# A change to a kernel

A Trainium2 kernel in raw Bass. Each change is traced through the code before it is run; then its result is given, and at the end why.

## The inputs

From the reference program:

~~~python
D_MODEL = 1024
BATCH = 1
SEQ = 256
DEPTH = 1
MIX_WIDTH = D_MODEL
HEAD_DIM = 64
ATTN_WIDTH = MIX_WIDTH // 2
N_Q_HEADS = ATTN_WIDTH // HEAD_DIM
N_KV_HEADS = 2
KV_GROUP = N_Q_HEADS // N_KV_HEADS
KV_WIDTH = N_KV_HEADS * HEAD_DIM
WINDOW = 128
ATTN_BLOCK = 128
LRU_WIDTH = MIX_WIDTH - ATTN_WIDTH
LRU_BLOCKS = 8
LRU_BLOCK_W = LRU_WIDTH // LRU_BLOCKS
CONV_WIDTH = 4
LRU_C = 8.0
IN_SPLITS = [ATTN_WIDTH, ATTN_WIDTH + KV_WIDTH, ATTN_WIDTH + 2 * KV_WIDTH, ATTN_WIDTH + 2 * KV_WIDTH + LRU_WIDTH]
IN_COLS = ATTN_WIDTH + 2 * KV_WIDTH + 2 * LRU_WIDTH
N_EXPERTS = 32
TOP_K = 4
D_EXPERT = D_MODEL
SWIGLU_LIMIT = 7.0
SWIGLU_ALPHA = 1.702
MOE_BLOCK = 256
EPS = 1e-6
DEPTH_2 = 2
GRID_W = 64
ROPE_THETA = 10000.0
Q_BLOCK = 128
MLA_HEADS = 8
MLA_Q_LORA = 256
MLA_KV_LORA = 128
MLA_NOPE = 64
MLA_ROPE = 32
MLA_V = 64
MLA_QK = MLA_NOPE + MLA_ROPE
GQA_HEADS = 8
GQA_KV_HEADS = 2
GQA_HEAD_DIM = 64
POOL_WINDOWS = (2, 4, 8, 16)
POOL_GROUPS = 4
POOL_GROUP = 128
CONV_W = 3
def setup_inputs(seed=0):
    out = dict(first_inputs(seed))
    for name, value in second_inputs(seed + 1).items():
        if name != "x":
            out[name + "_2"] = value
    return out
def setup_inputs(seed=0):
    import zlib
    import numpy as np
    out = dict(_drawn_inputs(seed))
    spreads = {}
    factors = {'b_rg_a': 8.0,
     'b_rg_x': 8.0,
     'sinks': 8.0,
     'b_router': 3.63,
     'b_gu': 6.686,
     'b_down': 8.0,
     'mla_q_norm_g_2': 6.686,
     'mla_q_head_g_2': 7.095,
     'mla_k_head_g_2': 6.75,
     'gqa_q_head_g_2': 8.0,
     'gqa_k_head_g_2': 8.0,
     'ffn_conv_b_2': 5.591}
    for name, (base, spread) in spreads.items():
        noise = np.random.default_rng([zlib.crc32(name.encode()), seed]).standard_normal(out[name].shape)
        drawn = base * np.exp(spread * noise) if base else spread * noise
        out[name] = __import__('jax').numpy.asarray(drawn.astype(out[name].dtype))
    for name, factor in factors.items():
        out[name] = (out[name] * factor).astype(out[name].dtype)
    return out
~~~

## The kernel

This version passes the check below. Parts that the changes do not touch are left out, as marked.

~~~python
from contextlib import ExitStack
import numpy as np
import concourse.bass as bass
from concourse import mybir
F32 = mybir.dt.float32
F32R = mybir.dt.float32r
I32 = mybir.dt.int32
U32 = mybir.dt.uint32
ALU = mybir.AluOpType
ACT = mybir.ActivationFunctionType
AX = mybir.AxisListType
P = 128
T = 256
TT = T // P
D = 1024
DT = D // P
EPS = 1e-6
HD = 64
NH = 8
NE = 32
# ... lines 21 to 28 left out
FEW = 64
FEWER = 32
LIMIT, ALPHA = 7.0, 1.702
RING = 24576
LRING = 10240
MRING = 16384
NI, NG, NB, NW = 4, 16, 6, 26
BR = (2, 1, 0)
FIRST = ("w_gq1", "w_po0", "w_gkv", "w_po1")
HEAP = 21600
# ... lines 39 to 44 stand in the diff
ROUNDS = 4
CLASSES = ((64, 1), (96, 2), (160, 3), (256, 4))
class Signal:
    def __init__(self, sem, per=0):
        self.sem, self.per = sem, per
    def at(self, count, run=None):
        return count if run is None else run * self.per + count
# ... lines 52 to 67 left out
        self.drain, self.prior, last = [], [], {}
# ... lines 69 to 83 left out
        self.at, self.over = {}, {}
# ... lines 85 to 157 left out
    at, off = {}, 0
    for k, v in parts.items():
        at[k] = (off, v.shape[1])
        off += v.shape[1]
    return np.concatenate(list(parts.values()), 1).astype(np.float32), at
VEC1 = {"b_ada": 48, "c": 8, "g_mix": 8, "conv_w": 16, "conv_b": 4, "b_rg_a": 4, "b_rg_x": 4, "lam": 4,
        "g_attn": 4, "g_lru": 4, "g_ffn": 8, "g_final": 8, "sinks": 8, "b_router": 32, "b_gu": NE * 16}
# ... lines 165 to 167 left out
    at, off = {}, 0
    for k, n in table.items():
        at[k] = (off, n)
        off += n
    return at, off
def build(nc, dram, out, stop=None):
    ctx = ExitStack()
    CAT = dram["const_at"]
    V1, V1N = columns(VEC1)
    V2, V2N = columns(VEC2)
    CN = dram["consts"].shape[1]
    def sb(name, shape, dt=F32):
        return ctx.enter_context(nc.sbuf_tensor(name, shape, dt))
    def signal(name, per=0):
        return Signal(ctx.enter_context(nc.semaphore(name)), per)
    with ctx:
        xT = sb("xT", [P, DT, T])
        consts = sb("consts_sb", [P, CN])
        vec1 = sb("vec1", [P, V1N])
        vec2_all = sb("vec2_all", [P, NL, V2N])
        vec2 = sb("vec2", [P, V2N])
        counts_i = sb("counts_i", [1, NE + 1], I32)
        with nc.sbuf_tensor("ring", [P, RING], F32) as ring, nc.sbuf_tensor("heap", [P, HEAP], F32) as heap:
            pass
        sb("layer_ring", [P, LRING])
        h_hi, h_lo = sb("h_hi", [P, DT, T], F32R), sb("h_lo", [P, DT, T], F32R)
        w_hi, w_lo = sb("w_hi", [P, 2, UNIT], F32R), sb("w_lo", [P, 2, UNIT], F32R)
        f_hi, f_lo = sb("f_hi", [P, FT, T], F32R), sb("f_lo", [P, FT, T], F32R)
        sb("between", [P, 16384 - LRING])
        bias_pair = sb("bias_pair", [P, 2, 512], F32R)
        bias_sel = sb("bias_sel", [P, 2, FEW], F32R)
        psum = [ctx.enter_context(nc.psum_tensor(f"bank{b}", [P, 512], F32))[:, :] for b in range(8)]
        def const(name, n=None):
            o, w = CAT[name]
            return consts[:, o:o + (n or w)]
        def v1(name, i=None):
# ... lines 204 to 208 left out
        class Carve:
            def __init__(self, spare=False):
                self.areas = [[heap, 0, HEAP]] + ([[ring, LRING + 2 * DT * T + 4 * UNIT, RING]] if spare else [])
            def __call__(self, *shape):
                n = int(np.prod(shape))
                for a in self.areas:
                    if a[1] + n <= a[2]:
                        ap = a[0][:, a[1]:a[1] + n]
                        a[1] += n
                        break
                else:
                    raise ValueError(f"no room for {shape}")
                if len(shape) == 2:
                    return ap.rearrange("p (a b) -> p a b", a=shape[0])
                if len(shape) == 3:
                    return ap.rearrange("p (a b c) -> p a b c", a=shape[0], b=shape[1])
                return ap
# ... lines 226 to 228 left out
        mix_cols = {"w_xr": 512, "w_xg": 512, "w_kv": 384, "w_q": 512, "wo_l": D, "wo_a": D}
# ... lines 230 to 235 left out
        EXPERT = [(f"gu{q}", 4 * D) for q in range(GU)] + [(f"dn{j}", 2 * D) for j in range(4)]
        exp_stream = Stream(EXPERT, RING)
# ... lines 238 to 243 left out
        lay_stream = Stream(layer, LRING, again=True)
        LAY_LAST = {"w_lat": "ckv", "w_gq0": "gq0", "w_gkv": "gk",
                    "w_uq": "uq3", "w_ukv": "uv1", "pool_w": "pl1", "up0": "up1"}
        def piece(stream, name, a, b=None):
            o = stream.at[name]
            ap = ring[:, o:o + stream.size[name]]
            return ap.rearrange("p (k n) -> p k n", k=a) if b is None else \
                ap.rearrange("p (k g n) -> p k g n", k=a, g=b)
# ... lines 252 to 255 left out
        exp_in = {n: signal(f"in_{n}", 16) for n, _ in EXPERT}
# ... lines 257 to 260 left out
        bias_sent, bias_in = signal("bias_sent"), signal("bias_in")
        bias_rows = nc.dram_tensor("bias_rows", (NE, 2 * D), F32, kind="Internal").ap()
        take = Carve()
        hT = take(DT, T)
        sq = take(DT, T)
# ... lines 266 to 279 stand in the diff
        w_rg = take(2 * 4, 64)
        small = take(64)
        probs = take(NH, 384)
        pT = take(2, 384)
# ... lines 284 to 300 stand in the diff
            + [("kd", "act"), ("v", "act"), ("q0", "act")] + [(f"s{h}", "dve") for h in range(4)] \
            + [("ssl", "dve"), ("q1", "act")] + [(f"s{h}", "dve") for h in range(4, NH)]
        MIXFILLS = Fills(first + [("pt0", "act", 0), ("pt1", "act", 1), ("o0", "act", 2), ("pt2", "act", 0), ("pt3", "act", 1),
                                  ("ad1", "act", 3), ("o1", "act", 2), ("pt4", "act", 0), ("pt5", "act", 1), ("at1", "dve", 3),
# ... lines 305 to 325 left out
        chosen_ready, gate_ready, slots_ready = signal("chosen_ready"), signal("gate_ready"), signal("slots_ready")
        h2T = hT
        htok = sq.rearrange("p a b -> p (a b)").rearrange("p (a b) -> p a b", a=TT)
        take_e = Carve()
# ... lines 330 to 347 stand in the diff
                                    router[:, :, 128:161])
        gate_of = router[:, :, 96:129]
# ... lines 350 to 355 stand in the diff
        up_full, up_taken = signal("up_full", R), signal("up_taken", R)
        g_ready, sig_ready, hid_ready = signal("g_ready", 2 * R), signal("sig_ready", 2 * R), signal("hid_ready", 2 * R)
        hidT_full, hidT_ready = signal("hidT_full", 2 * R), signal("hidT_ready", 2 * R)
        sg_full, sg_ready = signal("sg_full", R), signal("sg_ready", R)
        y_full, y_ready = signal("y_full", R), signal("y_ready", R)
        combined = signal("combined", R)
        pick_ready, pickg_ready = signal("pick_ready", 1), signal("pickg_ready", 1)
        bias_split, bias_ready, sel_ready = signal("bias_split"), signal("bias_ready"), signal("sel_ready", 1)
# ... lines 364 to 368 left out
        take = Carve(spare=True)
        L = {}
        tail = Carve()
        tail.areas[0][1] = HEAP - 3 * DT * T - 64
        assert tail.areas[0][1] >= SPLIT - (RING - LRING)
        take.areas[0][2] = tail.areas[0][1]
        L["sq"], L["rs"], L["mk"] = tail(NH, T), tail(NH, T), tail(NH, T)
        L["stat"], L["rq"] = tail(3, 8), tail(2, 2 * NH)
        xgain = L["mk"]
        xg2_end = SPLIT - (RING - LRING)
        xgain2 = heap[:, xg2_end - DT * T:xg2_end].rearrange("p (a b) -> p a b", a=DT)
# ... lines 380 to 383 left out
        L["cq"], L["ckv"], L["krope"] = take(2, T), take(T), take(T)
        L["gq"], L["gk"], L["gv"] = take(4, T), take(2, T), take(TT, P)
        L["pool"] = take(4, T + 2 * PAD)
        L["sumA"], L["sumB"] = take(T + 2 * PAD), take(T + 2 * PAD)
        L["mq"], L["mv"] = take(NH, T), take(TT, 512)
        L["gates"] = take(24, T)
        turned_at = [take(4, T) for _ in range(3)][0:2]
# ... lines 391 to 394 left out
        L["pT"] = L["sq"].rearrange("p a b -> p (a b)").rearrange("p (a b) -> p a b", a=4)
# ... lines 396 to 433 left out
        S = {name: signal(f"l_{name}", per) for name, per in {
            "vecs": 1, "sq1": 4, "var1": 1, "std1": 2, "xg": 2 * DT, "h1": 7, "lsq": 1, "lvar": 1, "lstd": 1, "lat": 1,
            "gsq": 1, "gvar": 1, "gstd": 1, "gn": 1, "rope_g": 1, "qvar": 1, "qstd": 1,
            "ksq": 1, "kvar": 2, "kstd": 1, "kn": 1, "rope_m": 3, "krope": 1, "mixed": 1,
            "nmax": 2 * NH, "fold": 2, "pnorm": 2 * NH, "merged": 4, "sq2": 4, "var2": 1, "std2": 1,
            "h2": 2, "vals": FT, "conv": FT, "silu": FT, "ffact": FT,
# ... lines 440 to 483 left out
        def by_count(eng, e, expert):
            n = eng.value_load(counts_i[0:1, bass.ds(e, 1)], min_val=0, max_val=T)
            def among(classes):
# ... lines 487 to 490 left out
                with eng.If(n <= most):
# ... lines 492 to 497 left out
        def _(sp):
            def last_of(name):
                sp.wait_ge(mix_full.sem, MIXFILLS.full(name))
            w_in = dram["w_in"].rearrange("(k p) n -> p k n", p=P)
            w_ada = dram["w_ada"].rearrange("(k p) n -> p k n", p=P)
            w_out = dram["w_out"].rearrange("(k p) n -> p k n", p=P)
            def load_ada(r, c):
                sp.dma_start(ada(r, c), w_ada[:, c, ADA * r:ADA * (r + 1)]).then_inc(ada_in[c].sem, 16)
            sp.dma_start(vec1[:, :], dram["vec1"]).then_inc(vec1_in.sem, 16)
            sp.dma_start(consts[:, 0:2 * P], dram["consts"][:, 0:2 * P]).then_inc(vec1_in.sem, 16)
            sp.dma_start(xT[:, :, :], dram["xT"].rearrange("(k p) t -> p k t", p=P)).then_inc(x_in.sem, 16)
# ... lines 509 to 512 left out
            for g, w in enumerate(("w_rg_a", "w_rg_x")):
                sp.dma_start(w_rg[:, 4 * g:4 * g + 4, :],
                             dram[w].rearrange("(t b) i j -> (b i) t j", b=2)).then_inc(rg_in.sem, 16)
# ... lines 516 to 524 left out
            sp.dma_start(consts[:, 2 * P:], dram["consts"][:, 2 * P:]).then_inc(late_in.sem, 16)
# ... lines 526 to 528 left out
            last_of("ad0")
            for name, k in (("wo_l", 4), ("wo_a", 0)):
                sp.dma_start(mix_piece(name), w_out[:, k:k + 4, :]).then_inc(mix_in[name].sem, 16)
            sp.dma_start(w_route, dram["w_router"].rearrange("(k p) n -> p k n", p=P)).then_inc(route_in.sem, 16)
            sp.dma_start(vec2_all[:, :, :], dram["vec2"]).then_inc(route_in.sem, 16)
            sp.dma_start(b_down, dram["b_down"]).then_inc(route_in.sem, 16)
            for c in range(DT):
                last_of("xr1" if c < 2 else "xg1" if c < 4 else "v" if c == 4 else "q1")
                load_ada(1, c)
            for c in range(DT):
                if c < DT - 1:
                    sp.wait_ge(ada_used.sem, DT - 1 + c + 1)
                else:
                    last_of("ad1")
                load_ada(2, c)
            sp.wait_ge(bias_sent.sem, 16)
            sp.wait_ge(merged_ready.sem, 1)
# ... lines 546 to 554 stand in the diff
                    if name.startswith("gu"):
                        sp.dma_start(piece(exp_stream, name, 1)[:, 0, :], gu[:, j, :]).then_inc(exp_in[name].sem, 16)
                    else:
                        sp.dma_start(piece(exp_stream, name, 1)[:, 0, :], dn[:, j // 2, j % 2, :]).then_inc(exp_in[name].sem, 16)
            def after_mixer(name):
                lo = exp_stream.at[name]
                return mix_full.sem, MIXFILLS.full("mo3" if mix_at["wo_l"] <= lo < MRING else "ad2")
# ... lines 562 to 575 stand in the diff
                sp.wait_ge(out_stored.sem, 16)
                return
            lay_names = [n for n, _ in layer]
            def load_layer(l, names, before):
                w_in2 = dram["w_in_2"][l].rearrange("(k p) n -> p k n", p=P)
                w_out2 = dram["w_out_2"][l].rearrange("(k p) n -> p k n", p=P)
                w_up = dram["ffn_w_up_2"][l].rearrange("(k p) (g n) -> p k g n", p=P, g=2)
                w_down = dram["ffn_w_down_2"][l].rearrange("(k p) n -> p k n", p=P)
                for name in names:
# ... lines 585 to 590 left out
                    elif before is None:
                        j = (lay_stream.at[name] + w - 1) // exp_stream.size["gu0"]
                        if j < GU - 1:
                            sp.wait_ge(gu_used.sem, gu_used.at(j + 1, NE - 1))
                        else:
                            sp.wait_ge(up_full.sem, up_full.at(R, NE - 1))
# ... lines 597 to 602 left out
                    if name == "w_lat":
                        sp.dma_start(piece(lay_stream, name, 8), w_in2[:, :, 0:416]).then_inc(here, 16)
                    elif name.startswith("w_gq"):
                        c = 416 + 256 * int(name[4])
                        sp.dma_start(piece(lay_stream, name, 8), w_in2[:, :, c:c + 256]).then_inc(here, 16)
                    elif name == "w_gkv":
                        dst = piece(lay_stream, name, 8)
# ... lines 610 to 615 left out
                    elif name.startswith("w_po"):
                        c = 1184 + 256 * int(name[4])
                        sp.dma_start(piece(lay_stream, name, 8), w_in2[:, :, c:c + 256]).then_inc(here, 16)
                    elif name == "w_uq":
                        sp.dma_start(piece(lay_stream, name, 2), dram["mla_w_uq_2"][l].rearrange("(k p) n -> p k n", p=P)) \
                          .then_inc(here, 16)
                    elif name == "w_ukv":
                        o = lay_stream.at[name]
                        sp.dma_start(ring[:, o:o + 1024], dram["mla_w_ukv_2"][l]).then_inc(here, 16)
                    elif name == "pool_w":
                        sp.dma_start(piece(lay_stream, name, 4), dram["pool_w_2"][l].rearrange("g c d -> c g d")) \
                          .then_inc(here, 16)
                    elif name.startswith("ga"):
                        n = int(name[2:])
                        c = 1696 + (n % 3) * D + 256 * (n // 3)
                        sp.dma_start(piece(lay_stream, name, 8), w_in2[:, :, c:c + 256]).then_inc(here, 16)
                    elif name.startswith("br"):
                        w_br = dram[("w_branch_mla_2", "w_branch_gqa_2", "w_branch_pool_2")[int(name[2])]][l]
                        c = 512 * int(name[3])
                        sp.dma_start(piece(lay_stream, name, 4), w_br.rearrange("(k p) n -> p k n", p=P)[:, :, c:c + 512]) \
                          .then_inc(here, 16)
                    elif name.startswith("wo"):
                        j = int(name[2])
                        sp.dma_start(piece(lay_stream, name, 8), w_out2[:, :, 256 * j:256 * (j + 1)]).then_inc(here, 16)
# ... lines 640 to 644 left out
                    elif name.startswith("down"):
                        j, c = int(name[4]), int(name[5])
                        sp.dma_start(piece(lay_stream, name, min(DN_K, FT - DN_K * c)),
                                     w_down[:, DN_K * c:min(DN_K * (c + 1), FT), 256 * j:256 * (j + 1)]).then_inc(here, 16)
# ... lines 649 to 656 left out
            for i in range(4):
                sp.wait_ge(lay_drained["dve"].sem, lay_drained["dve"].at(LF.drain[LF.index[f"dn{i}"]][1], NL - 1))
# ... lines 659 to 662 left out
        def _(pe):
# ... lines 664 to 822 left out
            for k in range(DT):
                pe.wait_ge(h_ready.sem, DT + k + 1)
                last = mm(b[0:NE, 0:T], w_route[:, k, :], h2T[:, k, :], start=k == 0, stop=k == DT - 1)
# ... lines 826 to 835 left out
            for t in range(TT):
                last = nc.tensor.transpose(b[:, NE * t:NE * (t + 1)], logits[:, P * t:P * (t + 1)], ident[0:NE, 0:NE])
# ... lines 838 to 843 left out
            mm(b[:, 0:NE], const("earlier"), chosen[:, 0, :], start=True, stop=True)
            mm(b[:, NE:2 * NE], const("ones"), chosen[:, 0, :], start=True, stop=False)
            mm(b[:, NE:2 * NE], const("earlier"), chosen[:, 1, :], start=False, stop=True)
# ... lines 847 to 849 left out
            both = (slice(0, FEW), slice(FEW, P))
            quarter = [slice(FEWER * j, FEWER * (j + 1)) for j in range(4)]
            def acc_of(f, c):
                return psum[4 + 2 * f + c // 2][:, T * (c % 2):T * (c % 2) + T]
            def gather(r, bank=2):
                for t in range(TT):
                    for f in range(2):
                        last = mm(psum[bank][both[f], :], pick[:, t, FEW * r:FEW * (r + 1)],
                                  htok[:, t, 512 * f:512 * (f + 1)], start=t == 0, stop=t == TT - 1)
                return last
            def turn_gathered(bank=0):
                for c in range(4):
                    last = nc.tensor.transpose(psum[bank][:, P * c:P * (c + 1)], x_tok[:, T * (c // 2) + c % 2:T * (c // 2 + 1):2], ident)
# ... lines 863 to 869 left out
            def turn_gates(r, o):
                for t in range(TT):
# ... lines 872 to 877 left out
            def gu_piece(k):
                return piece(exp_stream, f"gu{k // 2}", 2)[:, k % 2, :].rearrange("p (g f n) -> p g f n", g=2, f=2)
            def gu_input(x, k):
                return x[:, 2 * (k // 2 % 2) + k % 2, k // 4, :]
# ... lines 882 to 887 stand in the diff
            def biases():
                for g in range(2):
                    mm(psum[g], bias_sel.rearrange("p a b -> p (a b)"), bias_pair[:, g, :], start=True, stop=False,
                       skip_group_check=True)
# ... lines 892 to 899 left out
            def down_step(k, bank, x, o, n):
                wt = piece(exp_stream, f"dn{k // 2}", 2)[:, k % 2, :]
                for f in range(2):
                    last = mm(psum[bank][FEW * f:FEW * f + n, :], x[:, o:o + n], wt[:, 512 * f:512 * (f + 1)],
                              start=k == 0, stop=k == DT - 1)
                return last
            def down_at(k):
                c, f, b = k // 4, k // 2 % 2, k % 2
                return T * c + P * b + FEW * f
            def single(e, r, at, u, final):
# ... lines 910 to 919 left out
                last.then_inc(up_full.sem, u)
                pe.wait_ge(y_ready.sem, y_ready.at(R + at, e))
                pe.wait_ge(sg_ready.sem, sg_ready.at(R + at, e))
                combine(y_sb, sgT).then_inc(combined.sem, u)
# ... lines 924 to 930 left out
                for h in range(2):
# ... lines 932 to 934 left out
                    turn_hidden(3 if h == 0 else 1, hid[:, T * h:T * (h + 1)]).then_inc(hidT_full.sem, u)
                pe.wait_ge(g_ready.sem, g_ready.at(2 * (at + u), e))
                pe.wait_ge(x_ready.sem, x_ready.at(R + at + u, e))
                turn_gathered().then_inc(xT_full.sem, u)
                for k in range(DT):
# ... lines 940 to 946 stand in the diff
                last.then_inc(y_full.sem, u)
            def biases_few():
                for g in range(2):
                    for f in range(2):
                        for c in range(2):
                            mm(psum[2][quarter[2 * f + c], T * g:T * (g + 1)], bias_sel[:, f, 0:FEWER].bitcast(F32),
                               bias_pair.bitcast(F32)[:, g, T * c:T * (c + 1)],
                               start=g == 0, stop=False, skip_group_check=True)
            def gu_few(k, gate_done=None):
                wt = gu_piece(k)
                for g in range(2):
                    for f in range(2):
                        for c in range(2):
                            last = mm(psum[2][quarter[2 * f + c], T * g:T * (g + 1)], gu_input(xgC, k),
# ... lines 961 to 964 left out
            def few_at(k):
                c, f, b = k // 4, k // 2 % 2, k % 2
                return P * b + FEW * f + FEWER * c
            def double(e, r, at, u):
# ... lines 969 to 996 left out
                wide(DT - 1).then_inc(up_full.sem, u)
                few((DT - 2, DT - 1)).then_inc(up_full.sem, u)
                pe.wait_ge(sg_ready.sem, sg_ready.at(R + at, e))
                combine(y_sb, sgT).then_inc(combined.sem, u)
# ... lines 1001 to 1008 left out
                for h in range(2):
# ... lines 1010 to 1012 left out
                    turn_hidden(3 if h == 0 else 1, hid[:, T * h:T * (h + 1)]).then_inc(hidT_full.sem, u)
                pe.wait_ge(up_taken.sem, up_taken.at(to + u, e))
                pe.wait_ge(hid_ready.sem, hid_ready.at(2 * (to + u), e))
                turn_hidden(2, hid_c).then_inc(hidT_full.sem, 2 * u)
                pe.wait_ge(x_ready.sem, x_ready.at(R + at + 2 * u, e))
                turn_gathered().then_inc(xT_full.sem, u)
# ... lines 1019 to 1025 stand in the diff
                        last.then_inc(y_full.sem, u)
                    for k in (2 * j, 2 * j + 1):
                        last = down_step(k, 2, hidT, down_at(k), FEW)
                    last.then_inc(*((dn_used.sem, 1) if j < 3 else (y_full.sem, u)))
                pe.wait_ge(y_ready.sem, y_ready.at(R + to, e))
                combine(y_c, sgC).then_inc(combined.sem, u)
# ... lines 1032 to 1042 left out
            for t in range(TT):
                last = nc.tensor.transpose(b[0:NE, P * t:P * (t + 1)], gate[:, t, :], ident)
# ... lines 1045 to 1050 left out
            for d in range(DT):
                mm(acc[d], b_down[:, P * d:P * (d + 1)], gateT[0:NE, :], start=d % 2 == 0, stop=False,
# ... lines 1053 to 1055 left out
            with pe.Fori(0, NE) as e:
                by_count(pe, e, expert)
            pe.wait_ge(y_ready.sem, y_ready.at(R, NE))
            combine(y_sb, sgT).then_inc(combined.sem, R)
            pe.wait_ge(xT_ready.sem, xT_ready.at(R, NE))
# ... lines 1061 to 1337 left out
        def _(act):
# ... lines 1339 to 1352 left out
            f(small[:, 4:8], small[:, 0:4], ACT.Exp, scale=-1.0).then_inc(lam_exp.sem, 1)
# ... lines 1354 to 1359 left out
            for i in range(2):
                out_of(f"xr{i}", xr[:, 2 * i:2 * i + 2, 3:3 + T])
                drained(f"xr{i}")
# ... lines 1363 to 1387 left out
            f(lru_t, lru_t, ACT.Sqrt).then_inc(sqrt_ready.sem, 1)
# ... lines 1389 to 1393 left out
            f(sq_lru, lru_a, ACT.Square).then_inc(sqm_ready.sem, 1)
# ... lines 1395 to 1406 left out
            def turned(h):
                b = full(f"pt{h}")
                f(pT[:, h % 2, :], b[:, 0:384], ACT.Copy).then_inc(mix_drained["act"].sem, 1)
# ... lines 1410 to 1420 left out
            f(sq_attn, attnT, ACT.Square).then_inc(sqm_ready.sem, 1)
# ... lines 1422 to 1425 left out
            f(bias_pair[:, :, :], bias_raw, ACT.Copy).then_inc(bias_split.sem, 1)
            if stop == "mix":
                return
            for i in range(4):
                dve_drained(f"mo{i}")
                f(sq_x1[:, 2 * i:2 * i + 2, :], xT[:, 2 * i:2 * i + 2, :], ACT.Square).then_inc(sqm_ready.sem, 1)
# ... lines 1432 to 1436 left out
            out_of("lt", logits, lambda b: b[0:NE, 0:T])
# ... lines 1438 to 1440 left out
            for t in range(TT):
                ins = f(gexp[:, t, :], lg[:, t, :], ACT.Exp, bias=ntop[:, t, :])
            ins.then_inc(gate_exp.sem, 1)
            def gathered(at, e, bank):
                act.wait_ge(x_full.sem, x_full.at(at, e))
                return f(x_tok, psum[bank], ACT.Copy)
            def gated(at, u, e):
                for h in range(2):
                    act.wait_ge(g_ready.sem, g_ready.at(2 * at + (h + 1) * u, e))
                    f(act_s[:, T * h:T * (h + 1)], act_g[:, T * h:T * (h + 1)], ACT.Sigmoid, scale=ALPHA) \
                        .then_inc(sig_ready.sem, u)
            def next_input(at, u, e):
                act.wait_ge(xT_full.sem, xT_full.at(at, e))
                f(xgT.rearrange("p a b c -> p (a b c)"), psum[0], ACT.Copy).then_inc(xT_ready.sem, u)
            def single(e, at, u):
# ... lines 1456 to 1458 left out
                f(sgT, psum[3][:, 0:T], ACT.Copy).then_inc(sg_ready.sem, u)
                gathered(R + at + u, e, 2).then_inc(x_ready.sem, u)
                next_input(R + at + u, u, e)
                act.wait_ge(y_full.sem, y_full.at(at + u, e))
                f(y_sb, psum[2], ACT.Copy).then_inc(y_ready.sem, u)
            def double(e, at, u):
# ... lines 1465 to 1467 left out
                f(xgC.rearrange("p a b c -> p (a b) c"), psum[3].rearrange("p (q s) -> p q s", s=FEW)[:, :, 0:FEWER], ACT.Copy) \
# ... lines 1469 to 1471 left out
                f(act_sc, act_gc, ACT.Sigmoid, scale=ALPHA).then_inc(sig_ready.sem, 2 * u)
                act.wait_ge(combined.sem, combined.at(to, e))
                act.wait_ge(sg_full.sem, sg_full.at(to + u, e))
                f(sg_both, psum[3], ACT.Copy).then_inc(sg_ready.sem, 2 * u)
                gathered(R + to + u, e, 0).then_inc(x_ready.sem, u)
                next_input(R + to + u, u, e)
                act.wait_ge(y_full.sem, y_full.at(to, e))
                f(y_c, psum[3], ACT.Copy).then_inc(y_ready.sem, u)
                act.wait_ge(y_full.sem, y_full.at(to + u, e))
                f(y_sb, psum[2], ACT.Copy).then_inc(y_ready.sem, u)
# ... lines 1482 to 1488 left out
            f(x_tok, psum[2], ACT.Copy).then_inc(x_ready.sem, R)
            b = full("gT")
            f(gateT[0:NE, :], b[0:NE, 0:T], ACT.Copy).then_inc(mix_drained["act"].sem, 1)
# ... lines 1492 to 1498 stand in the diff
                f(sq[:, 2 * i:2 * i + 2, :], hT[:, 2 * i:2 * i + 2, :], ACT.Square).then_inc(sq_ready.sem, 1)
                f(L["sq"][:, 2 * i, :], hT[:, 2 * i, :], ACT.Square, scale=v1("g_final", 2 * i))
                f(L["sq"][:, 2 * i + 1, :], hT[:, 2 * i + 1, :], ACT.Square, scale=v1("g_final", 2 * i + 1)) \
                    .then_inc(S["sq1"].sem, 1)
            act.wait_ge(var_ready.sem, 5)
            for l in range(NL):
# ... lines 1505 to 1509 left out
                def out_of(name, dst, src=None, func=ACT.Copy, **kw):
# ... lines 1511 to 1517 left out
                def lead(n):
                    name, src, hi, _ = early_unit(n)
                    act.wait_ge(*lay_in.here(name, l))
                    f(hi, src, ACT.Copy).then_inc(S["whi"].sem, 1)
# ... lines 1522 to 1537 left out
                for i in range(2):
                    f(h_hi[:, 4 * i:4 * i + 4, :], L["h"][:, 4 * i:4 * i + 4, :], ACT.Copy).then_inc(S["hhi"].sem, 1)
# ... lines 1540 to 1618 left out
                def leading(n):
# ... lines 1620 to 1622 left out
                    f(hi, src, ACT.Copy).then_inc(S["whi"].sem, 1)
# ... lines 1624 to 1626 left out
                for i in range(2):
                    ready("hfull", i + 1)
                    f(h_hi[:, 4 * i:4 * i + 4, :], h_full[:, 4 * i:4 * i + 4, :], ACT.Copy).then_inc(S["hhi"].sem, 1)
                leading(3)
                ready("h2", 2)
                for ft in range(FT + 2):
# ... lines 1633 to 1649 left out
                    if ft >= 2:
                        ready("ffact", ft - 1)
                        f(f_hi[:, ft - 2, :], ff_t[:, (ft - 2) % 4, :], ACT.Copy).then_inc(S["fhi"].sem, 1)
# ... lines 1653 to 1662 left out
        def _(dve):
# ... lines 1664 to 1680 left out
            v.tensor_tensor(small[:, 0:4], small[:, 0:4], v1("lam"), ALU.max).then_inc(lam_exp_in.sem, 1)
            o = V1["b_rg_a"][0]
            v.tensor_scalar(small[:, 24:32], vec1[:, o:o + 8], 0.5, None, ALU.mult).then_inc(decay_ready.sem, 1)
# ... lines 1684 to 1696 left out
            v.tensor_scalar(decay, p4, 2.0, None, ALU.mult).then_inc(decay_ready.sem, 1)
            v.tensor_scalar(decay2, p4, -4.0, None, ALU.mult).then_inc(decay_ready.sem, 1)
# ... lines 1699 to 1730 left out
            v.tensor_tensor(gel, gel, xg, ALU.mult).then_inc(gel_poly.sem, 1)
# ... lines 1732 to 1738 left out
            v.tensor_scalar(lru_a, lru_a, -1.0, 1.0, ALU.mult, ALU.add).then_inc(a_ready.sem, 1)
# ... lines 1740 to 1750 left out
            def masked(half):
# ... lines 1752 to 1762 left out
                v.tensor_tensor(stat[:, 3, :, hs], sinks, stat[:, 0, :, hs], ALU.subtract).then_inc(negmax_ready.sem, 1)
            def normalized(half):
# ... lines 1765 to 1770 left out
                v.tensor_tensor(probs[:, hs, P:3 * P], probs[:, hs, P:3 * P],
                                stat[:, 5, 1, hs].unsqueeze(2).to_broadcast([P, 4, T]), ALU.mult).then_inc(probs_ready.sem, 1)
# ... lines 1773 to 1844 left out
            v.tensor_scalar(slot[:, :, 0:NE], slot[:, :, 0:NE], -1.0, None, ALU.add).then_inc(slots_ready.sem, 1)
# ... lines 1846 to 1866 left out
            v.tensor_tensor(gate, gexp, gsum[:, :, 1:2].to_broadcast([P, TT, NE]), ALU.mult).then_inc(gate_ready.sem, 1)
            v.memset(y_sb, 0.0).then_inc(y_ready.sem, R)
# ... lines 1869 to 1872 left out
            v.tensor_copy(router[:, 0, 60:61], gsum[:, 0, 0:1]).then_inc(slots_ready.sem, 1)
            def gate_part(h, u):
                part = slice(T * h, T * (h + 1))
                v.tensor_scalar(act_g[:, part], psum[0][:, part], LIMIT, None, ALU.min).then_inc(g_ready.sem, u)
            def up_part(h, at, u, e):
                part = slice(T * h, T * (h + 1))
                ins = v.tensor_scalar(act_u[:, part], psum[1][:, part], LIMIT, -LIMIT, ALU.min, ALU.max)
# ... lines 1880 to 1884 left out
                v.scalar_tensor_tensor(out=act_u[:, part], in0=act_u[:, part], scalar=1.0, in1=act_g[:, part],
# ... lines 1886 to 1888 left out
                v.tensor_tensor(hid[:, part], act_u[:, part], act_s[:, part], ALU.mult).then_inc(hid_ready.sem, u)
            def hidden_part(h, at, u, e):
                dve.wait_ge(hidT_full.sem, hidT_full.at(2 * at + (h + 1) * u, e))
                v.tensor_copy(hidT[:, T * h:T * (h + 1)], psum[3 if h == 0 else 1][:, 0:T]).then_inc(hidT_ready.sem, u)
            def wide_hidden(at, u, e):
# ... lines 1894 to 1897 left out
                dve.wait_ge(up_full.sem, up_full.at(at + u, e))
# ... lines 1899 to 1907 left out
            def double(e, at, u):
# ... lines 1909 to 1912 left out
                dve.wait_ge(up_full.sem, up_full.at(to + u, e))
                v.tensor_scalar(act_gc, psum[2][:, 0:T], LIMIT, None, ALU.min).then_inc(g_ready.sem, 2 * u)
                v.tensor_scalar(act_uc, psum[2][:, T:2 * T], LIMIT, -LIMIT, ALU.min, ALU.max).then_inc(up_taken.sem, u)
                dve.wait_ge(g_ready.sem, g_ready.at(2 * (to + u), e))
                dve.wait_ge(up_taken.sem, up_taken.at(to + u, e))
                v.scalar_tensor_tensor(out=act_uc, in0=act_uc, scalar=1.0, in1=act_gc, op0=ALU.add, op1=ALU.mult) \
# ... lines 1919 to 1921 left out
                v.tensor_tensor(hid_c, act_uc, act_sc, ALU.mult).then_inc(hid_ready.sem, 2 * u)
# ... lines 1923 to 1925 left out
                v.tensor_copy(hidT_c, psum[2][:, 0:T]).then_inc(hidT_ready.sem, 2 * u)
            def expert(e, rounds):
# ... lines 1928 to 1930 left out
                    else:
                        single(e, at, u, at + u == R)
                dve.wait_ge(sg_full.sem, sg_full.at(R, e))
# ... lines 1934 to 1940 stand in the diff
            c = Chain(dve, fin_chain)
            c.mark(v.tensor_copy(gains[:, 0:NL, :], vec2_all[:, :, V2["attn_norm"][0]:V2["attn_norm"][0] + DT]))
            c.step(v.memset(gains[:, NL, :], 0.0))
            c.step(v.tensor_tensor(gain0, gains[:, 0, :], v1("g_final"), ALU.mult))
            for k in range(DT + 1):
                if k < DT:
                    v.scalar_tensor_tensor(out=hT[:, k, :], in0=psum[4 + k // 2][:, T * (k % 2):T * (k % 2) + T],
                                           scalar=modT[:, 40 + k:41 + k], in1=xT[:, k, :], op0=ALU.mult, op1=ALU.add) \
                        .then_inc(x2_ready.sem, 1)
                if k >= 1:
                    dve.wait_ge(x2_ready.sem, k)
                    v.tensor_scalar(xgain[:, k - 1, :], hT[:, k - 1, :], gain0[:, k - 1:k], None, ALU.mult) \
                        .then_inc(S["xg"].sem, 1)
            dve.wait_ge(fin_full.sem, 1)
            c.step(v.tensor_scalar(c2, psum[3][:, 0:T], 1.0 / D, EPS, ALU.mult, ALU.add))
            v.reciprocal(c2, c2).then_inc(var_ready.sem, 1)
            dve.wait_ge(var_ready.sem, 5)
            for l in range(NL):
# ... lines 1959 to 1984 left out
                taken(v.scalar_tensor_tensor(out=r1, in0=full("ss1")[:, 0:T], scalar=1.0 / D, in1=c2, op0=ALU.mult,
# ... lines 1986 to 2155 left out
                for i in range(4):
# ... lines 2157 to 2159 left out
                    for k in (2 * i, 2 * i + 1):
                        v.tensor_scalar(xgain2[:, k, :], xT[:, k, :], v2("ffn_norm", k), None, ALU.mult).then_inc(S["xg"].sem, 1)
# ... lines 2162 to 2181 left out
                for ft in range(FT + 2):
# ... lines 2183 to 2210 left out
                    if ft < FT:
# ... lines 2212 to 2215 left out
                        v.tensor_copy(L["stat"][:, 0, 0:1], L["stat"][:, 0, 1:2]).then_inc(S["conv"].sem, 1)
# ... lines 2217 to 2220 left out
                def added(i):
# ... lines 2222 to 2224 left out
                    for k in (2 * i, 2 * i + 1):
                        g = gains[:, bass.ds(l + 1, 1), k:k + 1].rearrange("p a b -> p (a b)")
                        v.tensor_scalar(xgain[:, k, :], xT[:, k, :], g, None, ALU.mult).then_inc(S["xg"].sem, 1)
# ... lines 2228 to 2235 left out
        def _(pool):
            g = nc.gpsimd
            g.memset(xr[:, :, 0:3], 0.0).then_inc(zeroed.sem, 1)
# ... lines 2239 to 2286 left out
def kernel(**inputs):
# ... lines 2288 to 2327 left out
    arrays, dram = {}, {"const_at": const_at}
    for name, a in sent.items():
        arrays[f"in_{name}"] = np.ascontiguousarray(a)
        dram[name] = nc.dram_tensor(f"in_{name}", a.shape, F32, kind="ExternalInput").ap()
# ... lines 2332 to 2335 left out
~~~

## The check

Each version is built for the chip and then run in the instruction-level simulator with its race detector on. The run must end, and the outputs must be finite and agree with the reference within bounds. A version can fail by a data race, a semaphore race, a deadlock, NaN or inf, wrong values, a read of memory that it has not written, or a refusal by the build. The simulator fills memory that was never written with NaN and refuses most reads of bytes that still belong to an earlier tile.

## Change 1, to the kernel above

~~~diff
--- before.py
+++ after.py
@@ -39,6 +39,7 @@
 UNIT = 2048
 DN_K = UNIT // T
 GU = 4
+STAGE = HEAP - TT * 320 - 4 * UNIT
 SPLIT = 2 * DT * T + 4 * UNIT + 2 * FT * T
 STOP = None
 LCH = {"dve": 125, "pool": 23}
@@ -266,14 +267,7 @@
         rstd = take(2, T)
         modT = take(48)
         scale1, scale2 = take(8), take(8)
-        qT = take(4, T)
-        kT = take(2, T)
         vtok = take(TT, P)
-        xr = take(4, 3 + T)
-        xg = take(4, T)
-        xc = take(4, T)
-        lru_a, lru_u = take(4, T), take(4, T)
-        lru_t = take(4, T)
         decay, decay2 = take(4), take(4)
         small_done = take(1)
         mod_rows = take(512)
@@ -284,17 +278,26 @@
         stat = take(8, 2, NH)
         attnT = take(4, T)
         w_route = take(DT, NE)
-        assert take.areas[0][1] <= 19800, take.areas
-        b_down = heap[0:NE, 19800:19800 + D]
+        b_down = heap[0:NE, STAGE - D:STAGE]
+        assert take.areas[0][1] <= STAGE - D, take.areas
+        take = Carve()
+        take.areas[0][1:] = [STAGE, STAGE + 4 * UNIT]
+        qT = take(4, T)
+        kT = take(2, T)
+        xr = take(4, 3 + T)
+        xg = take(4, T)
+        xc = take(4, T)
+        lru_a, lru_u = take(4, T), take(4, T)
+        lru_t = take(4, T)
         xn = sq
         merged = sq
         flat_probs = probs.rearrange("p a b -> p (a b)")
         lru_h = flat_probs[:, 1024:2048].rearrange("p (a b) -> p a b", a=4)
         gel = flat_probs[:, 2048:3072].rearrange("p (a b) -> p a b", a=4)
         sq_lru, sq_attn = lru_t, hT[:, 0:4, :]
-        sq_x1 = heap[:, 7500:7500 + DT * T].rearrange("p (a b) -> p a b", a=DT)
+        sq_x1 = flat_probs[:, 0:DT * T].rearrange("p (a b) -> p a b", a=DT)
         bias_cols = qT.rearrange("p a b -> p (a b)")[:, 0:512]
-        bias_raw = lru_a.rearrange("p a b -> p (a b)").rearrange("p (a b) -> p a b", a=2)
+        bias_raw = hT[:, 4:8, :].rearrange("p a b -> p (a b)").rearrange("p (a b) -> p a b", a=2)
         logits = attnT[0:NE, 0, :]
         first = [("ss1", "dve"), ("bg", "act"), ("ad0", "act"), ("at0", "dve"), ("xr0", "act"), ("xr1", "act"), ("xg0", "act"),
                  ("xg1", "act")] + [(f"rg{i}", "act") for i in range(4)] \
@@ -330,18 +333,20 @@
         take_e.areas[0][1] = 2 * DT * T + 2 * T + 64
         x_tok = take_e(512)
         xgT = take_e(4, 2, FEW)
-        act_g, act_u, act_s = take_e(512), take_e(512), take_e(512)
         hid, hidT, y_sb = take_e(512), take_e(512), take_e(512)
         sg_both = take_e(2 * T)
         sgT, sgC = sg_both[:, 0:T], sg_both[:, T:2 * T]
-        xgC = take_e(4, 2, FEWER)
-        act_gc, act_uc, act_sc, hid_c, hidT_c = take_e(T), take_e(T), take_e(T), take_e(T), take_e(T)
-        y_c = take_e(512)
         pick, pickg = take_e(TT, T), take_e(TT, 2 * T)
         gateT = take_e(T)
-        expert_end = take_e.areas[0][1]
+        assert take_e.areas[0][1] <= STAGE - D, take_e.areas
+        act_g, act_u, act_s = take_e(512), take_e(512), take_e(512)
+        xgC = take_e(4, 2, FEWER)
+        act_gc, act_uc, act_sc = take_e(T), take_e(T), take_e(T)
+        hid_c, hidT_c = act_uc, act_gc
+        y_c = take_e(512)
+        assert take_e.areas[0][1] <= STAGE, take_e.areas
+        staged = [heap[:, STAGE + UNIT * j:STAGE + UNIT * (j + 1)] for j in range(4)]
         router_at = HEAP - TT * 320
-        assert expert_end <= router_at, (expert_end, router_at)
         router = heap[:, router_at:HEAP].rearrange("p (a b) -> p a b", a=TT)
         lg, top8, top4, gsum = router[:, :, 0:32], router[:, :, 32:40], router[:, :, 40:48], router[:, :, 48:50]
         ntop, chosen, gate, slot = (router[:, :, 54:55], router[:, :, 64:96], router[:, :, 96:128],
@@ -350,6 +355,8 @@
         gexp, rest_lg = router[:, :, 192:224], router[:, :, 224:256]
         R = ROUNDS
         gu_used, dn_used = signal("gu_used", GU - 1), signal("dn_used", 3)
+        stage_in = [signal(f"stage_in{j}", 16) for j in range(4)]
+        moved = {"dve": signal("moved_by_dve", 2), "act": signal("moved_by_act", 2)}
         x_full, x_ready = signal("x_full", R), signal("x_ready", R)
         xT_full, xT_ready = signal("xT_full", R), signal("xT_ready", R)
         gate_full = signal("gate_full", R)
@@ -546,9 +553,13 @@
             for g in range(4):
                 sp.dma_start(bias_raw[NE * g:NE * (g + 1)],
                              bias_rows.rearrange("e (b f n) -> f e b n", b=2, f=2)[g % 2]).then_inc(bias_in.sem, 16)
+            def down_rows(e):
+                return dram["w_down"][e].rearrange("(f c p b) n -> p c f (b n)", f=2, c=2, b=2)
+            def load_staged(e, j):
+                sp.dma_start(staged[j], down_rows(e)[:, j // 2, j % 2, :]).then_inc(stage_in[j].sem, 16)
             def load_expert(e, free, names):
                 gu = dram["w_gu"][e].rearrange("(q p b) n -> p q (b n)", p=P, b=2)
-                dn = dram["w_down"][e].rearrange("(f c p b) n -> p c f (b n)", f=2, c=2, b=2)
+                dn = down_rows(e)
                 for name in names:
                     sp.wait_ge(*free(name))
                     j = int(name[2])
@@ -562,14 +573,20 @@
             def after_expert(e):
                 def free(name):
                     j = int(name[2])
-                    if name.startswith("gu"):
-                        return (gu_used.sem, gu_used.at(j + 1, e)) if j < GU - 1 else (up_full.sem, up_full.at(R, e))
-                    return (dn_used.sem, dn_used.at(j + 1, e)) if j < 3 else (y_full.sem, y_full.at(R, e))
+                    return (gu_used.sem, gu_used.at(j + 1, e)) if j < GU - 1 else (up_full.sem, up_full.at(R, e))
                 return free
             exp_names = [name for name, _ in EXPERT]
+            last_of("s7")
+            for j in range(4):
+                load_staged(1, j)
             load_expert(0, after_mixer, exp_names[0:2] + exp_names[4:8] + exp_names[2:4])
-            with sp.Fori(0, NE - 1) as e:
-                load_expert(e + 1, after_expert(e), exp_names)
+            with sp.Fori(0, NE - 2) as e:
+                load_expert(e + 1, after_expert(e), exp_names[0:4])
+                for j in range(4):
+                    by = moved["dve" if j < 2 else "act"]
+                    sp.wait_ge(by.sem, by.at(j % 2 + 1, e + 1))
+                    load_staged(e + 2, j)
+            load_expert(NE - 1, after_expert(NE - 2), exp_names[0:4])
             if stop == "moe":
                 sp.wait_ge(xin_ready.sem, 8)
                 sp.dma_start(out.rearrange("(k p) t -> p k t", p=P), xT[:, :, :]).then_inc(out_stored.sem, 16)
@@ -882,6 +899,9 @@
             def gu_arrived(e, k):
                 if k % 2 == 0:
                     pe.wait_ge(exp_in[f"gu{k // 2}"].sem, exp_in[f"gu{k // 2}"].at(16, e))
+            def down_arrived(e, j):
+                by = moved["dve" if j < 2 else "act"]
+                pe.wait_ge(by.sem, by.at(j % 2 + 1, e))
             def gu_freed(last, k):
                 if k % 2 and k < DT - 1:
                     last.then_inc(gu_used.sem, 1)
@@ -940,7 +960,7 @@
                     if k % 4 == 0:
                         pe.wait_ge(hidT_ready.sem, hidT_ready.at(2 * at + (k // 4 + 1) * u, e))
                     if r == 0 and k % 2 == 0:
-                        pe.wait_ge(exp_in[f"dn{k // 2}"].sem, exp_in[f"dn{k // 2}"].at(16, e))
+                        down_arrived(e, k // 2)
                     last = down_step(k, 2, hidT, down_at(k), FEW)
                     if final and k % 2 and k < DT - 1:
                         last.then_inc(dn_used.sem, 1)
@@ -1019,7 +1039,7 @@
                 pe.wait_ge(hidT_ready.sem, hidT_ready.at(2 * (to + u), e))
                 for j in range(4):
                     if r == 0:
-                        pe.wait_ge(exp_in[f"dn{j}"].sem, exp_in[f"dn{j}"].at(16, e))
+                        down_arrived(e, j)
                     for k in (2 * j, 2 * j + 1):
                         last = down_step(k, 3, hidT_c, few_at(k), FEWER)
                     if j == 3:
@@ -1492,7 +1512,18 @@
             act.wait_ge(xT_full.sem, R)
             f(xgT.rearrange("p a b c -> p (a b c)"), psum[0], ACT.Copy).then_inc(xT_ready.sem, R)
             act.wait_ge(slots_ready.sem, 2)
+            for j in (2, 3):
+                act.wait_ge(exp_in[f"dn{j}"].sem, 16)
+            f(router[:, 0, 62:63], router[:, 0, 60:61], ACT.Copy).then_inc(moved["act"].sem, 2)
             with act.Fori(0, NE) as e:
+                with act.If(e >= 1):
+                    for j in (2, 3):
+                        act.wait_ge(stage_in[j].sem, stage_in[j].at(0, e))
+                        if j == 2:
+                            act.wait_ge(dn_used.sem, dn_used.at(0, e))
+                        else:
+                            act.wait_ge(y_full.sem, y_full.at(0, e))
+                        f(piece(exp_stream, f"dn{j}", 1)[:, 0, :], staged[j], ACT.Copy).then_inc(moved["act"].sem, 1)
                 by_count(act, e, expert)
             for i in range(4):
                 act.wait_ge(x2_ready.sem, 2 * i + 2)
@@ -1934,7 +1965,15 @@
                 select_gates(e + 1).then_inc(pickg_ready.sem, 1)
                 dve.wait_ge(up_full.sem, up_full.at(R, e))
                 select_bias(e + 1).then_inc(sel_ready.sem, 1)
+            for j in (0, 1):
+                dve.wait_ge(exp_in[f"dn{j}"].sem, 16)
+            v.tensor_copy(router[:, 0, 61:62], gsum[:, 0, 0:1]).then_inc(moved["dve"].sem, 2)
             with dve.Fori(0, NE) as e:
+                with dve.If(e >= 1):
+                    for j in (0, 1):
+                        dve.wait_ge(stage_in[j].sem, stage_in[j].at(0, e))
+                        dve.wait_ge(dn_used.sem, dn_used.at(j - 2, e))
+                        v.tensor_copy(piece(exp_stream, f"dn{j}", 1)[:, 0, :], staged[j]).then_inc(moved["dve"].sem, 1)
                 by_count(dve, e, expert)
             dve.wait_ge(route_in.sem, 48)
             dve.wait_ge(combined.sem, combined.at(R, NE))
~~~

### Trace

1. Hunks in order.
 - `STAGE` = 21600 − 640 − 8192 = 12768.
 - qT, kT, xr, xg, xc, lru_a, lru_u and lru_t leave the low heap.
 - `b_down` moves to heap [11744, 12768). The eight mixer buffers are carved from STAGE. `sq_x1` moves onto probs, `bias_raw` onto hT[:, 4:8].
 - Expert scratch is reordered, `hid_c` becomes `act_uc`, `hidT_c` becomes `act_gc`, and `staged[0..3]` appear.
 - New semaphores: four `stage_in`, two `moved`.
 - SP: expert 1 is staged ahead, the loop has NE − 2 trips, and dn pieces are loaded directly only for expert 0.
 - PE: `down_arrived` replaces the `exp_in` dn waits in single and double.
 - ACT copies dn2 and dn3 from staging and DVE copies dn0 and dn1, under `If(e >= 1)`; each gets a priming write in router column 62 or 61.

2. Space. Low mixer: hT and sq 4096, rstd 4608, modT and scales 4672, vtok 4928, decays and small_done 4937, mod_rows 5449, w_rg 5961, small 6025, probs 9097, pT 9865, stat 9993, attnT 11017, w_route 11273, at most 11744. The STAGE carve uses 1024+512+1036+5×1024 = 7692 of 8192. Expert scratch: 4672 up to gateT at 9536, act_s at 11072, xgC at 11328, act_sc at 12096, y_c at 12608, at most 12768. Staging ends at 20960, exactly `router_at`. In bytes the heap is the same 86400 per partition as before. The asserts hold.

3. Does staging expert 1 overwrite live mixer data? The SP queue has already passed `last_of("ad1")`, `bias_sent` 16 and `merged_ready` 1, and then waits `last_of("s7")`. qT and kT are last read by the scores, and the `bias_cols` alias of qT has been sent. lru_a was itself the target of the old bias DMA under the same `merged_ready` wait. The LRU merge needs ssl, which read `sq_lru` in lru_t; xr, xg, xc and lru_u feed lru_a still earlier. That covers all eight buffers, though the merge lines themselves are left out.

4. Does the bias DMA into hT[:, 4:8] meet a projection still reading hT? In the fills, q1 precedes ad1. The Trainium skill's TensorE page states that matmuls start and complete in program order, so ad1 full means q1 has read hT. `sq_attn` uses only hT[:, 0:4]. The later h2T write needs `sqm_ready` from the `sq_x1` squares, which follow ACT's read of `bias_raw` in its strict FIFO; PE and the norm come after that. View shape: 4×256 becomes 2×512, as the DMA needs.

5. Is `sq_x1` at [6025, 8073) free when ACT writes it? It lies over probs and lru_h. The write follows `dve_drained("mo0")`, and mo needs the whole merged tensor, hence all attention and LRU results. Next tenants hid, hidT, y_sb, sg_both and pick are written after routing, which depends on the ss2 matmuls that read `sq_x1`.

6. Expert scratch now lies over more old buffers. x_tok covers mod_rows: the second scale is in ad2, so its transposes precede h2T, the logits and the gather that fills x_tok. act_g and act_u cover logits, read by PE transposes before gating. xgC covers w_route, read before that too. act_uc (11584–11840), act_sc and y_c overlap b_down: PE reads b_down before `pe.Fori`, and those writes require `up_full`, `g_ready` or `y_full` derived from later matmuls. No unordered pair arises.

7. Aliases in double. `v.tensor_tensor(hid_c, act_uc, act_sc, ALU.mult)` is now exactly in place, element for element. `hidT_c` overwrites act_gc after `hidT_full`; that transpose needed `hid_ready`, whose product needed ACT's sigmoid, so act_gc has been read by both users. A later double writes act_gc after an `up_full` that PE issues after the earlier down steps, so PE has finished hidT_c and hid_c.

8. Semaphore counts, expert 0: DVE waits dn0 and dn1 `exp_in` at 16 and adds 2; ACT does the same for dn2 and dn3. PE waits `moved` at 1 and 2, and gets both. Expert 1: `stage_in` 16; DVE waits `dn_used` at 1 (j=0) and 2 (j=1), ACT at 3, then `y_full` at R. Each is exactly the last use in expert 0. `moved` rises to 3 and 4, as PE expects from `at(1,1)` and `at(2,1)`. Does `dn_used.at(j - 2, e)` go negative? Only at e=0, where the If skips it.

9. Middle, SP trip e=14: gu pieces of expert 15, then `moved` at 31 and 32 (the copies of expert 15), then staging of 16. Only one load per `stage_in` is in flight, so no increments mix. Last: trip 29 stages 31 after the copies of 30; `load_expert(31)` follows `after_expert(30)`. DVE and ACT at e=31 wait `stage_in` 496 = 31×16, and 31 loads were sent.

10. Can this lock? DVE at e+1 waits on down steps of e. PE needs hidden tiles, gather picks and the ACT copies for those, besides its weights and `moved` of e. The picks, `select_gates(e + 1)` and `select_bias(e + 1)` are done inside DVE's expert e. ACT ends expert e by waiting `y_full` itself, so its new wait adds no cycle. SP waiting on `moved` of e+1 holds back the staging of e+2 and its gu pieces, which need `gu_used` or `up_full` of e+1 anyway. Staging of e+1 was sent one trip earlier. The chain advances. Every class has at least one round, so every expert visits dn.

11. New operands: each piece view is [128, 2048], and so is staged. These are SBUF fp32 copies, legal on DVE and ACT. Columns 61 and 62 of router lie between ntop (54) and chosen (64). ACT reads column 60 after `slots_ready` 2, which DVE's write of it raises. Dn data stays fp32 and unscaled.

12. After the loop, xgain and L["sq"] cover staging. Their writers follow `combined` or `x2_ready`; these follow the final down steps, which waited on `moved`, so all staging reads are finished. Layer prefetch only enters ring [0, 10240), within gu pieces.

13. Six added semaphores: the skill gives 256, but the total cannot be formed from the printed lines.

14. Weighing: no fault was met. The riskiest access is the early DMA of expert 1 over the mixer buffers, closed by `sp.wait_ge(merged_ready.sem, 1)` together with `last_of("s7")`. Next is overwriting dn pieces, closed by the `dn_used` and `y_full` waits. The remaining risk is in the omitted lines and the semaphore total. A pass is forecast.

Verdict before the run: it passes the check (chance of passing: 82 in 100).

### Result

The version failed with a data race.

~~~text
RaceCondition: Single-core race (core 0)
WRITE(bias_pair) without proper synchronization with prior op WRITE(heap) that updates stage_in1 to 16, but this WRITE only waited on stage_in1 >= 0. The prior op is SDMA packets on HWDGE queue of SP (qSPDynamicHW) engines 0,1,2,3,4,5,6,7,8,9,10,11,12,13,14,15 (#49 on engine 0).
Prior Instruction I-124 :  SP DMACopy out=[dt.float32@heap_set+14816:[[21600, 128], [1, 2048]]] in=[dt.float32@in_w_down_set+1572864:[[2048, 128], [1, 2048]]] queue=qSPDynamicHW mode=Copy oob_is_err=True cce_op=AluOpType.bypass single_packet=False ant_dge_precooked=True  update:S[stage_in1]+=16
Current Instruction I-8990 : ACT Activation wait:S[bias_in]>=64 out=[dt.float32r@bias_pair_set:[[1024, 128], [1, 1024]]] in=[dt.float32@heap_set+1024:[[21600, 128], [1, 1024]], 0, 1, 0] func=ActivationFunctionType.Copy  update:S[bias_split]++1
~~~

## Why change 1 failed

Another version passed the same check. Against the failing version (the hunks that bear on the fault; 2 others are left out):

~~~diff
--- before.py
+++ after.py
@@ -41,6 +41,7 @@
 GU = 4
 STAGE = HEAP - TT * 320 - 4 * UNIT
 SPLIT = 2 * DT * T + 4 * UNIT + 2 * FT * T
+BIAS = STAGE - 2 * 512 - 2 * FEW
 STOP = None
 LCH = {"dve": 125, "pool": 23}
 ROUNDS = 4
@@ -194,7 +195,7 @@
         h_hi, h_lo = sb("h_hi", [P, DT, T], F32R), sb("h_lo", [P, DT, T], F32R)
         w_hi, w_lo = sb("w_hi", [P, 2, UNIT], F32R), sb("w_lo", [P, 2, UNIT], F32R)
         f_hi, f_lo = sb("f_hi", [P, FT, T], F32R), sb("f_lo", [P, FT, T], F32R)
-        sb("between", [P, 16384 - LRING])
+        sb("between", [P, RING + BIAS - LRING - SPLIT])
         bias_pair = sb("bias_pair", [P, 2, 512], F32R)
         bias_sel = sb("bias_sel", [P, 2, FEW], F32R)
         psum = [ctx.enter_context(nc.psum_tensor(f"bank{b}", [P, 512], F32))[:, :] for b in range(8)]
@@ -273,13 +274,13 @@
         mod_rows = take(512)
         w_rg = take(2 * 4, 64)
         small = take(64)
-        probs = take(NH, 384)
-        pT = take(2, 384)
         stat = take(8, 2, NH)
         attnT = take(4, T)
         w_route = take(DT, NE)
-        b_down = heap[0:NE, STAGE - D:STAGE]
-        assert take.areas[0][1] <= STAGE - D, take.areas
+        b_down = take(D)[0:NE, :]
+        probs = take(NH, 384)
+        pT = take(2, 384)
+        assert take.areas[0][1] <= STAGE, take.areas
         take = Carve()
         take.areas[0][1:] = [STAGE, STAGE + 4 * UNIT]
         qT = take(4, T)
@@ -333,18 +334,17 @@
         take_e.areas[0][1] = 2 * DT * T + 2 * T + 64
         x_tok = take_e(512)
         xgT = take_e(4, 2, FEW)
-        hid, hidT, y_sb = take_e(512), take_e(512), take_e(512)
+        hidT, y_sb = take_e(512), take_e(512)
         sg_both = take_e(2 * T)
         sgT, sgC = sg_both[:, 0:T], sg_both[:, T:2 * T]
-        pick, pickg = take_e(TT, T), take_e(TT, 2 * T)
-        gateT = take_e(T)
-        assert take_e.areas[0][1] <= STAGE - D, take_e.areas
         act_g, act_u, act_s = take_e(512), take_e(512), take_e(512)
         xgC = take_e(4, 2, FEWER)
         act_gc, act_uc, act_sc = take_e(T), take_e(T), take_e(T)
-        hid_c, hidT_c = act_uc, act_gc
-        y_c = take_e(512)
-        assert take_e.areas[0][1] <= STAGE, take_e.areas
+        hid, hid_c, hidT_c = act_u, act_uc, act_gc
+        y_c = x_tok
+        pick, pickg = take_e(TT, T), take_e(TT, 2 * T)
+        gateT = take_e(T)
+        assert take_e.areas[0][1] <= BIAS, take_e.areas
         staged = [heap[:, STAGE + UNIT * j:STAGE + UNIT * (j + 1)] for j in range(4)]
         router_at = HEAP - TT * 320
         router = heap[:, router_at:HEAP].rearrange("p (a b) -> p a b", a=TT)
~~~

The rule is in the code. `ring` and `heap` are opened in a `with` whose body is `pass`, so their bytes go back and `sb("layer_ring", ...)` and what follows are laid over them. Up to `bias_pair` that is LRING + SPLIT + (16384 − LRING) = 16384 + SPLIT words. Less RING, and assuming packing in order, `bias_pair` starts at heap 4096 + 512·FT.

FT is not printed, but it is bounded. Clearing the passing kernel's expert scratch, which ends at 13120, needs FT ≥ 18; ending `bias_sel` by `router_at`, 20960, needs FT ≤ 30. Every start from 13312 to 19456 lies in `staged`, heap 12768 to 20960.

The message agrees: the DMA at heap 14816 (`staged[1]`) and ACT's copy into `bias_pair` write common bytes. ACT waits only for `bias_in`, and SP issues the first `load_staged(1, j)` without waiting for that copy.

It is no checker quibble. Each `load_staged(e + 2, 1)` rewrites bytes that `biases()` and `biases_few()` read for later experts, so wrong values are to be expected on a chip too (inferred, not run).

The repair cures it: `BIAS` and the new size of `between` place `bias_pair` at heap 11616, with `bias_sel` ending at STAGE. Expert scratch now ends at 11584, under its assert, and `b_down` ends at 8457. The pT bytes that remain there are dead once o3 is full, which ACT has waited for before its copy into `bias_pair`.

The trace in hindsight. Step 3 asked which live data staging would overwrite and answered "That covers all eight buffers". It assumed that only names carved from `heap` occupy heap bytes. No step visited the `with ... pass` block or sized `between`, although step 12 worked with ring and heap as memory reused under other names.

The sum 16384 + SPLIT − RING, with the bounds on FT and set beside step 2's own STAGE range, would have shown the overlap. In the passing kernel those bytes were free by then: a `bias_pair` that meets `staged[1]` starts from 13824 to 16384, so `bias_sel` ends by 17536, and there `probs` and `pT`, 13717 to 17557, were dead once o3 was full.

Step 2's arithmetic stands, but its asserts compare `Carve` cursors only and cannot see `bias_pair` or `bias_sel`. The closing sentence of step 6, "No unordered pair arises", covers scratch alone. Step 14 named the right DMA as riskiest, then closed it with waits for the mixer, which do not order ACT's write of `bias_pair`.

To carry over. When a change gives a long-lived use to a gap in a tensor whose allocation was closed early, work out the offset of every tensor allocated over it afterwards and test those against the new range, not only the carved names.
